# A change to a kernel

A Trainium2 kernel in Tile for eight cores. Each change is traced through the code before it is run; then its result is given, and at the end why.

## The inputs

From the reference program:

~~~python
D_MODEL = 2048
BATCH = 1
SEQ = 256
DEPTH = 2
MLSTM_HEADS = 4
MLSTM_V_DIM = D_MODEL // (2 * MLSTM_HEADS)
MLSTM_QK_DIM = MLSTM_V_DIM // 2
MLSTM_CHUNK = 64
CONV_WIDTH = 4
HEAD_DIM = 64
ATTN_HEADS = D_MODEL // (2 * HEAD_DIM)
KV_HEADS = 4
WINDOW = 128
ATTN_BLOCK = WINDOW
D_FF = 4 * D_MODEL
NORM_EPS = 1e-6
N_MOD = 6
MLSTM_QK_W = MLSTM_HEADS * MLSTM_QK_DIM
MLSTM_V_W = MLSTM_HEADS * MLSTM_V_DIM
ATTN_Q_W = ATTN_HEADS * HEAD_DIM
ATTN_KV_W = KV_HEADS * HEAD_DIM
D_MIX = MLSTM_V_W + ATTN_Q_W
IN_SIZES = (MLSTM_QK_W, MLSTM_QK_W, MLSTM_V_W, MLSTM_V_W, MLSTM_HEADS, MLSTM_HEADS, ATTN_Q_W, ATTN_KV_W, ATTN_KV_W)
D_IN = sum(IN_SIZES)
kernel_name = 'hymba_mlstm_swa_sink_alibi_sandwich_adaln'
_drawn_inputs = setup_float32
def setup_float32(seed: int = 0) -> dict:
    key = jax.random.key(0)
    ks = jax.random.split(key, 24)
    nrm = jax.random.normal
    L = DEPTH
    def gain(k, shape):
        return 1.0 + 0.05 * nrm(k, shape, jnp.float32)
    return {
        'x': nrm(ks[0], (BATCH, SEQ, D_MODEL), jnp.float32),
        'c': nrm(ks[1], (BATCH, D_MODEL), jnp.float32),
        'w_ada': 0.5 * D_MODEL ** -0.5 * nrm(ks[2], (L, D_MODEL, N_MOD * D_MODEL), jnp.float32),
        'b_ada': 0.02 * nrm(ks[3], (L, N_MOD * D_MODEL), jnp.float32),
        'g_pre_mix': gain(ks[4], (L, D_MODEL)),
        'g_post_mix': gain(ks[5], (L, D_MODEL)),
        'g_pre_mlp': gain(ks[6], (L, D_MODEL)),
        'g_post_mlp': gain(ks[7], (L, D_MODEL)),
        'w_in': D_MODEL ** -0.5 * nrm(ks[8], (L, D_MODEL, D_IN), jnp.float32),
        'conv_w': CONV_WIDTH ** -0.5 * nrm(ks[9], (L, CONV_WIDTH, 2 * MLSTM_QK_W), jnp.float32),
        'conv_b': 0.02 * nrm(ks[10], (L, 2 * MLSTM_QK_W), jnp.float32),
        'b_i': 0.1 * nrm(ks[11], (L, MLSTM_HEADS), jnp.float32),
        'b_f': jnp.linspace(3.0, 6.0, MLSTM_HEADS, dtype=jnp.float32)[None, :] + 0.1 * nrm(ks[12], (L, MLSTM_HEADS), jnp.float32),
        'g_mlstm_head': gain(ks[13], (L, MLSTM_HEADS, MLSTM_V_DIM)),
        'g_attn_out': gain(ks[14], (L, ATTN_Q_W)),
        'attn_sinks': 0.5 * nrm(ks[15], (L, ATTN_HEADS), jnp.float32),
        'w_out': D_MIX ** -0.5 * nrm(ks[16], (L, D_MIX, D_MODEL), jnp.float32),
        'w_up': D_MODEL ** -0.5 * nrm(ks[17], (L, D_MODEL, D_FF), jnp.float32),
        'w_down': D_FF ** -0.5 * nrm(ks[18], (L, D_FF, D_MODEL), jnp.float32),
    }
def setup_float32(seed=0):
    import zlib
    import numpy as np
    out = dict(_drawn_inputs(seed))
    spreads = {}
    factors = {'g_post_mlp': 2.854,
     'conv_b': 8.0,
     'b_i': 64.0,
     'g_mlstm_head': 21.615,
     'g_attn_out': 11.638,
     'g_post_mix': 2.751,
     'attn_sinks': 3.57}
    for name, (base, spread) in spreads.items():
        noise = np.random.default_rng([zlib.crc32(name.encode()), seed]).standard_normal(out[name].shape)
        drawn = base * np.exp(spread * noise) if base else spread * noise
        out[name] = jnp.asarray(drawn.astype(out[name].dtype))
    for name, factor in factors.items():
        out[name] = (out[name] * factor).astype(out[name].dtype)
    return out
def setup_inputs():
    return {k: jnp.asarray(v).astype(jnp.bfloat16) for k, v in setup_float32(0).items()}
~~~

## The kernel

This version passes the check below. Parts that the changes do not touch are left out, as marked.

~~~python
import numpy as np
from concourse import mybir
import concourse.bass as bass
BF = mybir.dt.bfloat16
F32 = mybir.dt.float32
ALU = mybir.AluOpType
AF = mybir.ActivationFunctionType
AX = mybir.AxisListType
A8 = ("core_a", "core_b", "hbm")
G8 = [list(range(8))]
NK = 16
EPS = 1e-6
def input_shard_spec():
    return {
        "c": (None, A8),
        "w_ada": (None, A8, None),
        "w_out": (None, None, A8),
        "w_up": (None, None, A8),
        "w_down": (None, A8, None),
        "b_i": (None, ("core_a", "core_b")),
        "b_f": (None, ("core_a", "core_b")),
        "g_mlstm_head": (None, ("core_a", "core_b"), "hbm"),
        "g_attn_out": (None, A8),
        "attn_sinks": (None, A8),
    }
def _tables():
    r = np.arange(128)[:, None].astype(np.float64)
    u = np.arange(256)[None, :].astype(np.float64)
    dist = r + 128 - u
    valid = (dist >= 0) & (dist < 128)
    tab = np.zeros((8, 128, 2, 256), np.float32)
    for core in range(8):
        for j in range(2):
            slope = 2.0 ** (-8.0 * (2 * core + j + 1.0) / 16)
            tab[core, :, j] = np.where(valid, -slope * dist, -1e30)
    sel = np.zeros((8, 5, 128), np.float32)
    for m in range(4):
        sel[2 * m: 2 * m + 2, m] = 1.0 / 256
    sel[:, 4] = 1.0 / 1024
    s = np.arange(128)[:, None]
    t = np.arange(128)[None, :]
    ident = np.eye(128, dtype=np.float32)
    triu = (s <= t).astype(np.float32)
    mask = np.where(s <= t, 0.0, 1e30).astype(np.float32)
    tab = tab.reshape(8, 128, 512)
    bf = mybir.dt.np(BF)
    hi = tab.astype(bf)
    lo = (tab - hi.astype(np.float32)).astype(bf)
    return np.stack([hi, lo], 2), sel, np.concatenate([ident, triu, mask], 1)
LIM = 4
SLACK = 0.25
WARM = (4, 0.1)
class _Plan:
    def __init__(self):
        self.ev, self.procs, self.n = {}, [], 0
        self.free, self.eng = {}, {}
        self.t, self.worked, self.last = 0.0, False, None
        self.dma, self.ends = 0.0, []
        self.phases = 0
        self.done = []
        self.lim = LIM
        self.used = set()
    def op(self, eng, cost):
        if self.last is None:
            dep = 0.0
        elif self.last == eng:
            dep = 0.0 if eng == "PE" else 0.1
        else:
            dep = 0.2 if self.last == "PE" else 0.14
        st = max(self.t + dep, self.eng.get(eng, 0.0))
        self.last = eng
        self.eng[eng] = self.t = st + cost
        self.worked = True
        self.used.add(eng)
    def load(self, us):
        self.dma = max(self.t + 1.0, self.dma) + us
        self.ends.append(self.dma)
        return self.dma + 1.0
    def next_load(self):
        return self.ends[-self.lim] + 1.2 if len(self.ends) >= self.lim else self.t + 0.1
    def send(self, us):
        self.dma = max(self.t + 0.9, self.dma) + us
        return self.dma + 0.6
    def spawn(self, gen, prio=0.0):
        self.procs.append([self.t, prio, self.n, gen, None, False, self.last])
        self.n += 1
    def set(self, name, dt=0.0):
        self.ev[name] = self.t + dt
    def phase(self):
        self.phases += 1
        return -1.0 + 0.01 * self.phases
    def at(self, name, t):
        self.ev[name] = t
    def rel(self, tag):
        self.free[tag].append(self.t)
    def run(self):
        while self.procs:
            ready = []
            for p in self.procs:
                t, w = p[0], p[4]
                if w is not None:
                    if w[0] == "+":
                        if not self.free[w[1:]]:
                            continue
                        t = max(t, min(self.free[w[1:]]))
                    elif w not in self.ev:
                        continue
                    else:
                        t = max(t, self.ev[w])
                ready.append((max(t, self.eng.get("PE", 0.0)) if p[5] else t, p[1], p[2], t, p))
            assert ready, [p[4] for p in self.procs]
            lo = min(ready)[0]
            _, _, _, t, p = min((r[1], r[0], r[2], r[3], r[4]) for r in ready if r[0] <= lo + SLACK)
            w = p[4]
            if w is not None and w[0] == "+":
                f = self.free[w[1:]]
                f.remove(min(f))
            p[4] = None
            self.cur = p
            self.t, self.worked, self.last = t, False, p[6]
            self.used = set()
            try:
                r = next(p[3])
            except StopIteration:
                self.procs.remove(p)
                continue
            p[6] = self.last
            p[5] = self.used == {"PE"} or (p[5] and not self.used)
            if isinstance(r, str):
                p[0], p[4] = self.t, r
            elif isinstance(r, list):
                p[0] = max(self.t, r[0])
            elif isinstance(r, tuple):
                p[0] = self.t
            else:
                p[0] = self.t + (r if r > 2.0 or not self.worked else 0.0)
class _Eng:
    def __init__(self, plan, eng, kind):
        self._plan, self._eng, self._kind = plan, eng, kind
    def __getattr__(self, name):
        f = getattr(self._eng, name)
        if name in ("partition_id", "snap", "dma_start", "preload_act_table_set"):
            return f
        def call(*a, **k):
            out = k.get("out", a[0] if a else None)
            n = 1
            for d in out.shape[1:]:
# ... lines 148 to 150 left out
            if kind == "PE":
                rhs = k.get("rhs", None)
                if rhs is None:
                    c = 0.066 * (out.shape[-1] + 63) / 128
                else:
                    m = 1
                    for d in rhs.shape[1:]:
                        m *= d
                    c = max(0.026, m * 0.00052 * (4 if rhs.dtype == F32 else 1))
            elif kind == "ACT":
                c = 0.13 + n * 0.00072
            elif kind == "DVE":
                if name == "tensor_reduce":
                    n = 1
                    for d in k["in_"].shape[1:]:
                        n *= d
                fast = all(x.dtype == BF for x in srcs if len(x.shape) > 1 and x.shape[-1] > 2) and out.dtype == BF
                c = 0.07 + n * (0.0065 if name == "reciprocal" else 0.00052 if fast else 0.00104)
            else:
                c = 0.1 + n * 0.0021
            self._plan.op(kind, c)
            return f(*a, **k)
        return call
def kernel(tc, ins, outs):
    ET = mybir.EngineType
    with tc.manual_schedule(engines={ET.PE, ET.Activation, ET.DVE, ET.SP}):
        _body(tc, ins, outs)
def _body(tc, ins, outs):
    nc = tc.nc
    plan = _Plan()
    V, S = _Eng(plan, nc.vector, "DVE"), _Eng(plan, nc.scalar, "ACT")
    PE, GP, SP = _Eng(plan, nc.tensor, "PE"), _Eng(plan, nc.gpsimd, "Pool"), nc.sync
# ... lines 183 to 202 left out
    RING = 22
    plan.free = {"mx": [0.0] * 7, "ring": [0.0] * RING}
    bulk = []
    def load(out, in_):
        i = SP.dma_start(out=out, in_=in_)
        if len(bulk) >= plan.lim:
            tc.add_manual_dep(i.ins, bulk[-plan.lim].ins.name,
                              mybir.DependencyInfo(mybir.DependencyClass.Sync, mybir.DependencyReason.DATA),
                              reason="throttle")
        bulk.append(i)
    xown = [ap_.tile([16, 2048], BF, name=f"xown{h}", tag=f"rmix{h}") for h in range(2)]
    consts = cp.tile([128, 384], F32, name="consts")
    rowsc = cp.tile([2, 128], BF, name="rowsc")
    rows1a = cp.tile([32, 128], BF, name="rows1a")
    rows1b = cp.tile([96, 128], BF, name="rows1b")
    rows2 = cp.tile([20, 128], BF, name="rows2")
    rowsb = [cp.tile([96, 128], BF, name=f"rowsb{l}") for l in range(2)]
    convb = cp.tile([1, 2, 2, 128], BF, name="convb")
    tab = cp.tile([128, 2, 512], BF, name="tab")
    sel = cp.tile([8, 5, 128], F32, name="sel")
    gb = cp.tile([128, 2, 2], BF, name="gb")
    snk = cp.tile([128, 2, 2], BF, name="snk")
# ... lines 225 to 228 left out
    def grow(t, nm):
        GP.dma_start(out=t, in_=ins[nm].rearrange("l (k p) -> (l k) p", p=128))
    def brow(l):
        GP.dma_start(out=rowsb[l][:], in_=ins["b_ada"][l].rearrange("(k p) -> k p", p=128))
# ... lines 233 to 248 left out
    RATE = 0.36
    def ld(us, *pieces):
        for out, in_ in pieces:
            load(out, in_)
            d = plan.load(us / len(pieces))
            yield [plan.next_load()]
        return d
    def loader():
        yield 1.5
        def ring(shape, name):
            return wp.tile(shape, BF, name=name, tag="ring", bufs=RING)
        def adas(l, i0, i1):
            src = ins["w_ada"][l].rearrange("(k p) c -> p k c", p=128)
            for i in range(2 * i0, 2 * i1):
                yield "+ring"
                t = ring([128, 2, 1024], f"ada{l}_{i}")
                d = yield from ld(1.58, *((t[:, k, :], src[:, k, 1024 * i:1024 * i + 1024]) for k in range(2)))
                ada[(l, i)] = t
                plan.at(f"ada{l}_{i}", d)
        def win(l):
            if l:
                yield "m1done"
            src = ins["w_in"][l].rearrange("(k p) c -> p k c", p=128)
            r = W[("in", l)] = {}
            n = wp.tile([128, 16, 264], BF, name=f"wn{l}", tag="wn")
            g8 = wp.tile([128, 16, 2, 4], BF, name=f"wg{l}", tag="wg")
            def cols(nms):
                for nm in nms:
                    off, idx = {"q": (0, head), "k": (512, head), "a": (3080, pid), "o": (2048, pid)}[nm]
                    t = wp.tile([128, 16, 128], BF, name=f"w{nm}{l}", tag=f"w{nm}")
                    d = yield from ld(2.9, *((t[:, k:k + 4, :], src[:, k:k + 4, bass.ds(idx * 128 + off, 128)])
                                             for k in (0, 4, 8, 12)))
                    r[nm] = t
                    plan.at(f"w{nm}{l}", d)
            d = yield from ld(0.9, (g8[:].rearrange("p k a b -> p k (a b)"), src[:, :, 3072:3080]))
            for a, off, w, us in ((192, head * 64 + 4104, 64, 1.5), (128, head * 64 + 4360, 64, 1.5),
                                  (0, pid * 128 + 1024, 128, 2.9)):
                st = 4 if w == 128 else 8
                d = yield from ld(us, *((n[:, k:k + st, a:a + w], src[:, k:k + st, bass.ds(off, w)])
                                        for k in range(0, 16, st)))
            r["n"] = n
            r["g"] = g8
            plan.at(f"wn{l}", d)
            yield from cols("qkao")
        def wout(l):
            r = W[("out", l)] = []
            src = ins["w_out"][l].rearrange("(k p) c -> p k c", p=128)
            for k in (1, 0):
                yield "+ring"
                t = ring([128, 8, 256], f"wout{l}_{k}")
                d = yield from ld(1.6, *((t[:, j:j + 4, :], src[:, 8 * k + j:8 * k + j + 4, :]) for j in (0, 4)))
                r.insert(0, t)
                plan.at(f"wout{l}_{k}", d)
        def up(l):
            r = W[("up", l)] = []
            src = ins["w_up"][l].rearrange("(k p) c -> p k c", p=128)
            for i in range(8):
                yield "+ring"
                r.append(ring([128, 2, 1024], f"up{l}_{i}"))
                d = yield from ld(1.6, *((r[-1][:, j, :], src[:, 2 * i + j, :]) for j in range(2)))
                plan.at(f"up{l}_{i}", d)
        def down(l):
            r = W[("down", l)] = []
            src = ins["w_down"][l].rearrange("(k p) c -> p k c", p=128)
            for i in range(8):
                yield "+ring"
                r.append(ring([128, 2048], f"dn{l}_{i}"))
                d = yield from ld(1.6, *((r[-1][:, j:j + 1024], src[:, i, j:j + 1024]) for j in (0, 1024)))
                plan.at(f"dn{l}_{i}", d)
        def weave(main, extra, every):
            n = 0
            done = False
            for d in main:
                yield d
                if isinstance(d, str):
                    continue
                n += 1
                while n % every == 0 and not done:
                    try:
                        e = next(extra)
                    except StopIteration:
                        done = True
                        break
                    yield e
                    if not isinstance(e, str):
                        break
            yield from extra
        def chain(*g):
            for x in g:
                yield from x
        yield from adas(0, 0, 2)
        SP.dma_start(out=tab[:], in_=d_tab[bass.ds(pid, 1)].rearrange("a p b f -> (a p) b f"))
        yield from win(0)
        SP.dma_start(out=sel[:], in_=d_sel[:, :, :])
        yield from adas(0, 2, 4)
        yield from weave(chain(wout(0), up(0)), adas(0, 4, 5), 1)
        yield from down(0)
        yield from adas(0, 5, 6)
        yield from adas(1, 0, 5)
        yield from win(1)
        plan.lim = LIM - 1
        yield from chain(wout(1), up(1))
        yield from weave(down(1), adas(1, 5, 6), 2)
    ident = consts[:, 0:128]
    triu = consts[:, 128:256]
    mask = consts[:, 256:384]
    identb = cp.tile([128, 128], BF, name="identb")
    onesf = cp.tile([128, 128], F32, name="onesf")
    V.memset(onesf[:], 1.0)
    onesb = cp.tile([128, 128], BF, name="onesb")
    V.memset(onesb[:], 1.0)
    epst = cp.tile([128, 1], F32, name="epst")
    V.memset(epst[:], EPS)
    zcol = cp.tile([128, 1], F32, name="zcol")
    V.memset(zcol[:], 0.0)
    onet = cp.tile([128, 1], F32, name="onet")
    V.memset(onet[:], 1.0)
    raw = cp.tile([128, 2, 260], BF, name="raw")
    kq = cp.tile([128, 2, 256], BF, name="kq")
    vm = cp.tile([128, 2, 128], BF, name="vm")
    vz = cp.tile([128, 2, 2, 192], BF, name="vz")
    kaT = cp.tile([128, 256], BF, name="kaT")
    qz = [cp.tile([128, 2, 128], BF, name=f"qz{h}") for h in range(2)]
    V.memset(raw[:], 0.0)
    V.memset(vz[:], 0.0)
    vf = vz[:].rearrange("p b j c -> p b (j c)")
    for h in range(2):
        V.memset(qz[h][:], 0.0)
    lf = cp.tile([128, 2], F32, name="lf")
    gcl = cp.tile([128, 2], F32, name="gcl")
    Mb = [cp.tile([128, 128], F32, name=f"Mb{h}") for h in range(2)]
    gbf = cp.tile([128, 2, 2], F32, name="gbf")
    nsnk = cp.tile([128, 2, 2], F32, name="nsnk")
    cols2 = cp.tile([128, 20], F32, name="cols2")
    cact = cp.tile([128, 2], BF, name="cact")
    mods = [cp.tile([128, 6, 16], F32, name=f"mod{l}") for l in range(2)]
    bada = [cp.tile([128, 96], F32, name=f"bada{l}") for l in range(2)]
    gcol = cp.tile([128, 4, 2, 16], F32, name="gcol")
    diag = [[cp.tile([128, 4, 128], BF, name=f"dg{l}{j}") for j in range(2)] for l in range(2)]
    prod = [cp.tile([128, 4, 16, 16], BF, name=f"prod{h}") for h in range(2)]
    xT = [cp.tile([128, 16, 16], F32, name=f"xT{h}") for h in range(2)]
    S1a = [cp.tile([128, 16], F32, name=f"S1a{l}") for l in range(2)]
    S1m = [cp.tile([128, 16], F32, name=f"S1m{l}") for l in range(2)]
    Ga = [cp.tile([128, 16], F32, name=f"Ga{l}") for l in range(2)]
    Gm = [cp.tile([128, 16], F32, name=f"Gm{l}") for l in range(2)]
    V.tensor_copy(identb[:], ident)
    def rstd(out, in_, n, tmp):
        S.activation(out=tmp, in_=in_, func=AF.Ln, scale=1.0 / n, bias=epst[0:in_.shape[0], 0:1])
        S.activation(out=out, in_=tmp, func=AF.Exp, scale=-0.5)
    def sigmoid(out, xm, tmp):
        S.activation(out=tmp, in_=xm, func=AF.Exp, scale=-1.0)
        S.activation(out=tmp, in_=tmp, func=AF.Ln, bias=onet[:, 0:1])
        S.activation(out=out, in_=tmp, func=AF.Exp, scale=-1.0)
    def exchange(out, in_, stream, us, **kw):
        with tc.collective(replica_groups=G8, shared_outs=[out], sems=1, stream=stream) as cc:
            inc = cc.remote_dma_broadcast_einops(out, in_, remote_sem=cc.sems[0], **kw)
            cc.wait_inc(cc.sems[0], inc, acquire=[out])
        return [plan.send(us)]
    def pre_c():
        yield 2.5
        yield "+mx"
        p = px.tile([128, 2], BF, name="p2c", tag="mx")
        PE.transpose(p[:], rowsc[:], identb[0:2, 0:2])
        yield 0.3
        ccol = cp.tile([128, 2], F32, name="ccol")
        V.tensor_copy(ccol[:], p[:])
        plan.rel("mx")
        cs = cp.tile([128, 2], F32, name="cs")
        V.tensor_scalar(out=cs[:], in0=ccol[:], scalar1=-40.0, scalar2=None, op0=ALU.max)
        yield 0.3
        sigmoid(cs[:], cs[:], cs[:])
        yield 1.0
        V.tensor_tensor(out=cact[:], in0=ccol[:], in1=cs[:], op=ALU.mult)
        plan.set("cact", 0.2)
    def pre_a():
        yield 7.0
        yield "+mx"
        p = px.tile([128, 32], BF, name="pg0", tag="mx")
        PE.transpose(p[:], rows1a[:], identb[0:32, 0:32])
        yield "+mx"
        p2 = px.tile([128, 96], BF, name="pba0", tag="mx")
        PE.transpose(p2[:], rowsb[0][:], identb[0:96, 0:96])
        yield 0.3
        V.tensor_copy(gcol[:, 0].rearrange("p b c -> p (b c)"), p[:])
        V.tensor_copy(bada[0][:], p2[:])
        plan.rel("mx")
        plan.rel("mx")
    def pre_b():
        yield 18.5
        yield "+mx"
        p = px.tile([128, 20], BF, name="p2", tag="mx")
        PE.transpose(p[:], rows2[:], identb[0:20, 0:20])
        yield 0.3
        V.tensor_copy(cols2[:], p[:])
        plan.rel("mx")
        V.tensor_copy(gbf[:], gb[:].rearrange("p j l -> p l j"))
        V.tensor_scalar(out=nsnk[:], in0=snk[:], scalar1=-1.0, scalar2=None, op0=ALU.mult)
        for l in range(2):
            yield 0.5
            for j in range(2):
                for w in range(4):
                    c = 8 * j + 4 * l + w
                    (V if l == 0 else GP).tensor_scalar(
                        out=diag[l][j][:, w, :], in0=identb[:], scalar1=cols2[:, c:c + 1],
                        scalar2=None, op0=ALU.mult)
                yield 0.6
            if l == 0:
                grow(rows1b[0:32, :], "g_post_mix")
                grow(rows1b[32:64, :], "g_pre_mlp")
                grow(rows1b[64:96, :], "g_post_mlp")
                brow(1)
                plan.set("rows1b", 8.0)
        yield "rows1b"
        yield "+mx"
        pt = px.tile([128, 96], BF, name="pg", tag="mx")
        PE.transpose(pt[:], rows1b[:], identb[0:96, 0:96])
        yield "+mx"
        p2 = px.tile([128, 96], BF, name="pba1", tag="mx")
        PE.transpose(p2[:], rowsb[1][:], identb[0:96, 0:96])
        yield 0.3
        V.tensor_copy(gcol[:, 1:4].rearrange("p a b c -> p (a b c)"), pt[:])
        V.tensor_copy(bada[1][:], p2[:])
        plan.rel("mx")
        plan.rel("mx")
        plan.set("gcol")
    def der_scale(dst, l, i, g):
        V.scalar_tensor_tensor(out=dst[:], in0=mods[l][:, i, :], scalar=1.0, in1=gcol[:, g, l, :],
                               op0=ALU.add, op1=ALU.mult)
    def der_gate(dst, l, i, g):
        V.tensor_tensor(out=dst[:], in0=mods[l][:, i, :], in1=gcol[:, g, l, :], op=ALU.mult)
    def mod_group(*chunks):
        n = 16 * len(chunks)
        l0, i0 = chunks[0]
        tag = f"{l0}_{i0}"
        pm = None
        for q, (l, i) in enumerate(chunks):
            for half in range(2):
                yield f"ada{l}_{2 * i + half}"
                w = ada[(l, 2 * i + half)]
                if pm is None:
                    yield "+mx"
                    pm = px.tile([128, 96], F32, name=f"pm{tag}", tag="mx")
                for c in range(8):
                    o = 16 * q + 8 * half + c
                    for k in range(2):
                        mm(pm[:, o:o + 1], lhsT=w[:, k, 128 * c:128 * c + 128], rhs=cact[:, k:k + 1],
                           start=k == 0, stop=k == 1)
                yield (0.42,)
                plan.rel("ring")
        snd = sp.tile([128, 64], F32, name=f"ms{tag}", tag="msnd")
        V.tensor_copy(snd[:, 0:n], pm[:, 0:n])
        plan.rel("mx")
        rcvt = cp.tile([128, 8, 64], F32, name=f"mr{tag}", tag="mr")
        rcv = rcvt[:].rearrange("p r f -> p (r f)")[:, 0:8 * n].rearrange("p (r f) -> p r f", r=8)
        yield exchange(rcv, snd[:, 0:n], "M", 0.0114 * n, repeat="R p f -> S p R f")
        for q, (l, i) in enumerate(chunks):
            m = mods[l][:, i, :]
            V.tensor_reduce(out=m, in_=rcv[:, :, 16 * q:16 * q + 16].rearrange("p r f -> p f r"), axis=AX.X, op=ALU.add)
            V.tensor_tensor(out=m, in0=m, in1=bada[l][:, 16 * i:16 * i + 16], op=ALU.add)
        for l, i in chunks:
            if (l, i) == (0, 2) or (l, i) == (1, 0):
                yield "gcol"
            if i == 1:
                der_scale(S1a[l], l, 1, 0)
            elif i == 2:
                der_gate(Ga[l], l, 2, 1)
            elif i == 4:
                der_scale(S1m[l], l, 4, 2)
            elif i == 5:
                der_gate(Gm[l], l, 5, 3)
            plan.set(f"mod{l}_{i}", 0.2)
    def modproc():
        yield "cact"
        yield from mod_group((0, 0), (0, 1))
        yield from mod_group((0, 2), (0, 3), (0, 4))
        yield from mod_group((0, 5), (1, 0), (1, 1))
        yield from mod_group((1, 2), (1, 3), (1, 4))
        yield from mod_group((1, 5))
    def pre_h(h, out):
        yield 3.0 + 0.8 * h
        yield "+mx"
        po = px.tile([128, 16, 16], BF, name=f"po{h}", tag="mx")
        for k in range(16):
            PE.transpose(po[:, k, :], xown[h][:, 128 * k:128 * k + 128], identb[0:16, 0:16])
        yield 1.0
        V.tensor_copy(xT[h][:], po[:])
        plan.rel("mx")
        yield 0.5
        yield from prenorm(0, h, S1a[0], mods[0][:, 0, :], "mod0_1", out)
    PN = 1.06
    SUB = (-1.5, -0.5)
    def mixer(l, h, hk, out):
        st = "AB"[h]
        L = f"{l}{h}"
        pt = {}
        T = {}
        plan.cur[1] = plan.phase()
        def tpart(i):
            nm = "qkao"[i]
            yield f"w{nm}{l}"
            w = W[("in", l)][nm]
            if i != 1:
                yield "+mx"
                pt[i] = px.tile([128, 2 if i == 0 else 1, 128], F32, name=f"pt{i}{L}", tag="mx")
            po = pt[0][:, 1, :] if i == 1 else pt[i][:, 0, :]
            for k0 in (0, 8):
                for k in range(k0, k0 + 8):
                    mm(po, lhsT=w[:, k, :], rhs=hk(k), start=k == 0, stop=k == NK - 1)
                yield (PN / 2,)
        def npart(hn):
            yield f"wn{l}"
            w = W[("in", l)]["n"]
            if not h:
                V.tensor_copy(w[:, :, 256:258].unsqueeze(3), W[("in", l)]["g"][:, :, :, bass.ds(vhead, 1)])
                yield 0.1
            yield "+mx"
            pn = T["pn"] = px.tile([128, 264], F32, name=f"pn{L}", tag="mx")
            for k0 in (0, 8):
                for k in range(k0, k0 + 8):
                    mm(pn[:, 0:258], lhsT=hn(k), rhs=w[:, k, 0:258], start=k == 0, stop=k == NK - 1)
                yield (PN,)
            T["pn_left"] = 2
            plan.spawn(gates(), SUB[h])
            plan.spawn(nat(), SUB[h])
        def used(key):
            T[key] -= 1
            if not T[key]:
                plan.rel("mx")
        def gates():
            pn = T["pn"]
            z = sp.tile([128, 8], F32, name=f"gz{h}")
            yield 0.3
            V.tensor_tensor(out=z[:, 0:2], in0=pn[:, 256:258], in1=gbf[:, l, :], op=ALU.add)
            used("pn_left")
            yield 0.3
            S.activation(out=z[:, 2:3], in_=z[:, 1:2], func=AF.Abs)
            S.activation(out=z[:, 3:4], in_=z[:, 2:3], func=AF.Exp, scale=-1.0)
            S.activation(out=z[:, 4:5], in_=z[:, 3:4], func=AF.Ln, bias=onet[:, 0:1])
            yield 1.0
            V.scalar_tensor_tensor(out=lf[:, h:h + 1], in0=z[:, 1:2], scalar=0.0, in1=z[:, 4:5],
                                   op0=ALU.min, op1=ALU.subtract)
            lfb = sp.tile([128, 2, 128], F32, name=f"lfb{h}")
            V.tensor_copy(lfb[:, 0, :], lf[:, h:h + 1].to_broadcast([128, 128]))
            if h:
                V.tensor_copy(lfb[:, 1, :], lf[:, 0:1].to_broadcast([128, 128]))
            yield 0.4
            yield "+mx"
            pg = px.tile([128, 3, 128], F32, name=f"pgt{L}", tag="mx")
            mm(pg[:, 0, 0:1], lhsT=triu, rhs=lf[:, h:h + 1], start=True, stop=h == 0)
            if h:
                mm(pg[:, 0, 0:1], lhsT=onesf[:], rhs=lf[:, 0:1], start=False, stop=True)
            mm(pg[:, 1, :], lhsT=lfb[:, 0, :], rhs=triu, start=True, stop=h == 0)
            if h:
                mm(pg[:, 1, :], lhsT=lfb[:, 1, :], rhs=onesf[:], start=False, stop=True)
            yield 0.5
            V.tensor_tensor(out=gcl[:, h:h + 1], in0=z[:, 0:1], in1=pg[:, 0, 0:1], op=ALU.subtract)
            gbc = sp.tile([128, 128], F32, name=f"gbc{h}")
            V.tensor_copy(gbc[:], gcl[:, h:h + 1].to_broadcast([128, 128]))
            yield 0.5
            mm(pg[:, 2, :], lhsT=gbc[:], rhs=ident, start=True, stop=True)
            yield 0.5
            V.tensor_tensor_scan(out=Mb[h][:], data0=pg[:, 2, :], data1=zcol[:].to_broadcast([128, 128]),
                                 initial=0.0 if h == 0 else Mb[0][:, 127:128], op0=ALU.max, op1=ALU.max)
            E = T["E"] = sp.tile([128, 2, 128], F32, name=f"E{h}", tag=f"u{h}")
            dd = sp.tile([128, 128], F32, name=f"dd{h}", tag=f"dd{h}")
            V.scalar_tensor_tensor(out=dd[:], in0=Mb[h][:], scalar=gcl[:, h:h + 1], in1=mask,
                                   op0=ALU.subtract, op1=ALU.max)
            em = T["em"] = sp.tile([128, 128], F32, name=f"em{h}")
            V.tensor_tensor(out=em[:], in0=pg[:, 1, :], in1=Mb[h][:], op=ALU.add)
            plan.rel("mx")
            yield 1.2
            S.activation(out=E[:, h, :], in_=dd[:], func=AF.Exp, scale=-1.0)
            if h:
                S.activation(out=E[:, 0, :], in_=Mb[h][:], func=AF.Exp, scale=-1.0, bias=gcl[:, 0:1])
            S.activation(out=em[:], in_=em[:], func=AF.Exp, scale=-1.0)
            plan.set(f"E{L}", 0.7)
        def nat():
            pn = T["pn"]
            yield 0.3
            kan = sp.tile([128, 2, 64], BF, name=f"kan{h}")
            V.tensor_copy(kan[:], pn[:, 192:256].unsqueeze(1).to_broadcast([128, 2, 64]))
            S.copy(vm[:, h, :], pn[:, 0:128])
            yield 0.4
            yield "+mx"
            pk = px.tile([128, 128], BF, name=f"pk{L}", tag="mx")
            PE.transpose(pk[:], kan[:].rearrange("p a b -> p (a b)"), identb[:])
            S.copy(vz[:, h, :, 0:64], pn[:, 128:192].unsqueeze(1).to_broadcast([128, 2, 64]))
            used("pn_left")
            yield 0.4
            S.copy(kaT[:, 128 * h:128 * h + 128], pk[:])
            plan.rel("mx")
            plan.set(f"kaT{L}", 0.3)
        def conv():
            yield 0.2
            S.copy(raw[:, :, 3 + 128 * h: 131 + 128 * h], pt[0][:])
            plan.rel("mx")
            yield 0.5
            yield "+mx"
            pc = px.tile([128, 2, 128], F32, name=f"pc{L}", tag="mx")
            for j in range(2):
                for i in range(4):
                    mm(pc[:, j, :], lhsT=diag[l][j][:, i, :], rhs=raw[:, j, 128 * h + i:128 * h + i + 128],
                       start=i == 0, stop=False)
                mm(pc[:, j, :], lhsT=convb[:, j, l, :], rhs=onesb[0:1, :], start=False, stop=True)
            yield 0.8
            xm = sp.tile([128, 2, 128], F32, name=f"xm{h}")
            V.tensor_scalar(out=xm[:], in0=pc[:], scalar1=-40.0, scalar2=None, op0=ALU.max)
            yield 0.4
            sigmoid(xm[:], xm[:], xm[:])
            yield 1.2
            V.tensor_tensor(out=kq[:, :, 128 * h:128 * h + 128], in0=pc[:], in1=xm[:], op=ALU.mult)
            plan.rel("mx")
            yield 0.6
            yield "+mx"
            pS = px.tile([128, 2, 128], F32, name=f"pS{L}", tag="mx")
            for b in range(h + 1):
                mm(pS[:, b, :], lhsT=kq[:, 1, 128 * b:128 * b + 128],
                   rhs=kq[:, 0, 128 * h:128 * h + 128], start=True, stop=True)
            yield 0.3
            yield f"E{L}"
            E, em = T["E"], T["em"]
            Pt = sp.tile([128, 2, 128], BF, name=f"Ptm{h}")
            V.scalar_tensor_tensor(out=Pt[:, 0:h + 1, :], in0=pS[:, 0:h + 1, :], scalar=128.0 ** -0.5,
                                   in1=E[:, 0:h + 1, :], op0=ALU.mult, op1=ALU.mult)
            plan.rel("mx")
            yield 0.5
            yield "+mx"
            pnd = px.tile([128, 2, 128], F32, name=f"pnd{L}", tag="mx")
            for i in (1, 0):
                for b in range(h + 1):
                    mm(pnd[:, i, :], lhsT=onesb[:] if i else vm[:, b, :], rhs=Pt[:, b, :],
                       start=b == 0, stop=b == h)
            yield 0.4
            dn = sp.tile([128, 128], F32, name=f"dn{h}", tag=f"dd{h}")
            S.activation(out=dn[:], in_=pnd[:, 1, :], func=AF.Abs)
            yield 0.3
            V.tensor_tensor(out=dn[:], in0=dn[:], in1=em[:], op=ALU.max)
            rc = sp.tile([128, 128], F32, name=f"rc{h}")
            yield 0.1
            S.activation(out=rc[:], in_=dn[:], func=AF.Ln)
            S.activation(out=rc[:], in_=rc[:], func=AF.Exp, scale=-1.0)
            yield 0.1
            hr = T["hr"] = sp.tile([128, 128], F32, name=f"hr{h}")
            V.tensor_tensor(out=hr[:], in0=pnd[:, 0, :], in1=rc[:], op=ALU.mult)
            plan.rel("mx")
            yield 1.5
            S.activation(out=T["sq"][:, 0, :], in_=hr[:], func=AF.Square)
            plan.set(f"hr{L}", 0.3)
        def attn():
            yield 0.1
            for j in range(2):
                S.activation(out=qz[h][64 * j:64 * j + 64, j, :], in_=pt[2][64 * j:64 * j + 64, 0, :],
                             func=AF.Copy, scale=0.125)
            plan.rel("mx")
            yield 0.5
            yield f"kaT{L}"
            nk = 128 * (h + 1)
            yield "+mx"
            ps = px.tile([128, 2, 256], F32, name=f"ps{L}", tag="mx")
# ... lines 708 to 713 left out
            mx = sp.tile([128, 8, 2], F32, name=f"mxs{h}")
            V.tensor_reduce(out=mx[:, 0, :], in_=ps[:, :, 0:nk], axis=AX.X, op=ALU.max)
            V.scalar_tensor_tensor(out=mx[:, 2, :], in0=mx[:, 0, :], scalar=-1.0, in1=nsnk[:, l, :],
                                   op0=ALU.mult, op1=ALU.min)
            V.tensor_tensor(out=mx[:, 3, :], in0=mx[:, 2, :], in1=nsnk[:, l, :], op=ALU.subtract)
            yield 1.5
            pr = sp.tile([128, 2, 256], BF, name=f"pr{h}")
# ... lines 721 to 733 left out
            pp = px.tile([128, 2, 2, 128], BF, name=f"pp{L}", tag="mx")
# ... lines 735 to 738 left out
            prT = sp.tile([128, 2, 2, 128], BF, name=f"prT{h}")
# ... lines 740 to 743 left out
            pa = px.tile([128, 128], F32, name=f"pa{L}", tag="mx")
# ... lines 745 to 752 left out
            plan.rel("mx")
            plan.set(f"att{L}", 0.4)
        def ogate():
            yield 0.1
            og = T["og"] = sp.tile([128, 128], F32, name=f"og{h}")
            V.tensor_scalar(out=og[:], in0=pt[3][:, 0, :], scalar1=-40.0, scalar2=None, op0=ALU.max)
            plan.rel("mx")
            yield 1.0
            sigmoid(og[:], og[:], og[:])
            plan.set(f"og{L}", 0.9)
        T["sq"] = sp.tile([128, 2, 128], BF, name=f"sqm{h}")
        T["mix"] = sp.tile([128, 2, 128], BF, name=f"mix{h}")
        t_h = plan.t
        hc = ap_.tile([128, 16, 128], BF, name=f"hc{h}", tag=f"bufx{h}")
# ... lines 767 to 770 left out
        def hn(k):
            return hc[:, k, :]
        yield 0.9
        yield from npart(hn)
# ... lines 775 to 780 left out
        if h and l == 0:
            plan.set("m1done")
        plan.spawn(ogate(), SUB[h])
        plan.cur[1] = -1.6 + 0.1 * h
# ... lines 785 to 791 left out
        pst = px.tile([1, 256], F32, name=f"pst{L}", tag="mx")
        mm(pst[:], lhsT=onesb[:, 0:1], rhs=sq[:].rearrange("p a b -> p (a b)"), start=True, stop=True)
        yield 0.3
        sst = sp.tile([1, 256], F32, name=f"sst{h}")
        S.copy(sst[:], pst[:])
        plan.rel("mx")
        rst = cp.tile([8, 256], F32, name=f"rst{L}", tag=f"rst{h}")
        rmix = ap_.tile([128, 8, 2, 128], BF, name=f"rmix{L}", tag=f"rmix{h}")
# ... lines 800 to 811 left out
        pr4 = px.tile([128, 4, 128], F32, name=f"pr4{L}", tag="mx")
        yield "+mx"
        pr1 = px.tile([128, 128], F32, name=f"pr1{L}", tag="mx")
# ... lines 815 to 818 left out
        rs = sp.tile([128, 5, 128], F32, name=f"rsm{h}", tag=f"t5_{h}")
        rsb = sp.tile([128, 5, 128], BF, name=f"rsb{h}")
# ... lines 821 to 835 left out
        for c in range(2):
            yield "+mx"
            po.append(px.tile([128, 128], F32, name=f"pwo{c}{L}", tag="mx"))
# ... lines 839 to 848 left out
        ys = sp.tile([128, 8, 2, 16], BF, name=f"ys{h}")
        for c in range(2):
            (V.tensor_copy if c else S.copy)(ys[:, :, c, :], po[c][:].rearrange("p (s t) -> p s t", s=8))
            plan.rel("mx")
        yr = cp.tile([128, 8, 32], BF, name=f"yr{L}", tag=f"yr{h}")
# ... lines 854 to 856 left out
    def freed(key, n):
        users[key] = users.get(key, 0) + 1
        if users[key] == 2:
            for _ in range(n):
                plan.rel("ring")
    def bk(t):
        return t.unsqueeze(2).to_broadcast([128, 16, 16])
    def bt(t):
        return t.unsqueeze(1).to_broadcast([128, 16, 16])
    def sums(h, n):
        yield "+mx"
        ps = px.tile([128, n, 16], F32, name=f"pq{n}", tag="mx")
        for k in range(16):
            mm(ps[:], lhsT=onesb[:], rhs=prod[h][:, 4 - n:4, k, :], start=k == 0, stop=k == 15)
        yield 0.5
        return ps
    def send_h(l, h, xs, rs2, sh, out):
        V.tensor_tensor(out=xs, in0=xs, in1=bt(rs2), op=ALU.mult)
        hb = sp.tile([128, 16, 16], BF, name=f"hb{h}")
        V.tensor_tensor(out=hb[:], in0=xs, in1=bk(sh), op=ALU.add)
        rh = ap_.tile([128, 8, 256], BF, name=f"rh{l}{h}", tag=f"bufh{h}")
        yield exchange(rh[:], hb[:].rearrange("p k t -> p (k t)"), "AB"[h], 1.46, repeat="R p f -> S p R f")
        v = rh[:].rearrange("p r (k t) -> p r k t", k=16)
        def f(k):
            return v[:, :, k, :]
        f.full = v
        out.append(f)
    def post(l, h, y, G, S1, sh, gev, hev, out, psum=False):
        y3 = y.rearrange("p (k t) -> p k t", k=16)
        S.activation(out=prod[h][:, 0 if S1 is not None else 3], in_=y3, func=AF.Square)
        yield gev
        u = sp.tile([128, 16, 16], F32, name=f"u{h}", tag=f"u{h}")
# ... lines 889 to 894 left out
        yield 0.1
        n = 1 if S1 is None else 4
        ps = yield from sums(h, n)
        r = sp.tile([128, 6, 16], F32, name=f"rr{h}")
# ... lines 899 to 912 left out
        if S1 is None:
            return
        yield hev
        V.tensor_tensor(out=u[:], in0=xT[h][:], in1=bk(S1[:]), op=ALU.mult)
        yield from send_h(l, h, u[:], r[:, 5, :], sh, out)
        S.activation(out=prod[h][:, 3], in_=xT[h][:], func=AF.Square)
    def prenorm(l, h, S1, sh, hev, out):
        S.activation(out=prod[h][:, 3], in_=xT[h][:], func=AF.Square)
        yield 0.1
        ps = yield from sums(h, 1)
        r = sp.tile([128, 6, 16], F32, name=f"rr{h}")
        rstd(r[:, 5, :], ps[:, 0, :], 2048.0, r[:, 4, :])
        plan.rel("mx")
        yield hev
        u = sp.tile([128, 16, 16], F32, name=f"u{h}", tag=f"u{h}")
        V.tensor_tensor(out=u[:], in0=xT[h][:], in1=bk(S1[:]), op=ALU.mult)
        yield from send_h(l, h, u[:], r[:, 5, :], sh, out)
    def relu2(l, h, g, pu, uT):
        rl = sp.tile([128, 4, 128], F32, name=f"rl{h}", tag=f"t5_{h}")
        V.tensor_scalar(out=rl[:], in0=pu[:], scalar1=0.0, scalar2=None, op0=ALU.max)
        plan.rel("mx")
        yield 0.01
        S.activation(out=uT[:, 4 * g:4 * g + 4, :], in_=rl[:], func=AF.Square)
        plan.set(f"uT{l}{h}{g}", 0.14)
    def evac(l, h, g, pd, ys):
        (V.tensor_copy if g % 2 else S.copy)(
            ys[:, :, 4 * g:4 * g + 4, :].rearrange("p s c t -> p c s t"),
            pd[:].rearrange("p c (s t) -> p c s t", s=8))
        plan.rel("mx")
        plan.set(f"yd{l}{h}{g}")
        yield 0.1
    def mlp(l, h, hk, out):
        st = "AB"[h]
        plan.cur[1] = plan.phase()
        yield f"up{l}_0"
        up, dn = W[("up", l)], None
        uT = ap_.tile([128, 8, 128], BF, name=f"uT{l}{h}", tag=f"uT{h}")
        for g in range(2):
            yield "+mx"
            pu = px.tile([128, 4, 128], F32, name=f"pu{l}{h}{g}", tag="mx")
# ... lines 953 to 965 left out
        ys = ap_.tile([128, 8, 16, 16], BF, name=f"yd{l}{h}", tag=f"rmix{h}")
        for g in range(4):
            yield "+mx"
            pd = px.tile([128, 4, 128], F32, name=f"pd{l}{h}{g}", tag="mx")
# ... lines 970 to 983 left out
        yr = ap_.tile([128, 8, 256], BF, name=f"ydr{l}{h}", tag=f"bufx{h}")
        yield exchange(yr[:], ys[:].rearrange("p s c t -> p s (c t)"), st + "d", 1.46, rearrange="R p S f -> S p R f")
        plan.cur[1] = -1.6 + 0.1 * h
        yield "+mx"
        py = px.tile([128, 256], F32, name=f"py{l}{h}", tag="mx")
# ... lines 989 to 992 left out
    def half(h):
        hk = []
        yield from pre_h(h, hk)
        for l in range(2):
# ... lines 997 to 1000 left out
            if l == 0:
                yield from post(l, h, y2[0], Gm[0], S1a[1], mods[1][:, 0, :], "mod0_5", "mod1_1", hk, True)
            else:
                yield from post(l, h, y2[0], Gm[1], None, None, "mod1_5", None, None, True)
        xb = sp.tile([128, 16, 16], BF, name=f"xb{h}")
        V.tensor_copy(xb[:], xT[h][:])
        yield 0.4
        of = ap_.tile([16, 2048], BF, name=f"of{h}", tag=f"bufh{h}")
        for q in range(2):
            yield "+mx"
            pf = px.tile([16, 8, 128], BF, name=f"pf{h}{q}", tag="mx")
            for k in range(8):
                PE.transpose(pf[:, k, :], xb[:, 8 * q + k, :], identb[:])
            yield 0.6
            (V.tensor_copy if q else S.copy)(of[:, 1024 * q:1024 * q + 1024], pf[:].rearrange("p k t -> p (k t)"))
            plan.rel("mx")
        og_ = ap_.tile([128, 2048], BF, name=f"og{h}", tag=f"bufx{h}")
# ... lines 1018 to 1020 left out
    def keep_warm():
        junk = pz.tile([128, 128], F32, name="junk")
        yield 3.0
        while len(plan.done) < 2:
            for _ in range(WARM[0]):
                mm(junk[:], lhsT=identb[:], rhs=identb[:], start=True, stop=True)
            yield (0.0,)
            yield WARM[1]
# ... lines 1029 to 1039 left out
~~~

## The check

Each version is built for the chip and then run in the instruction-level simulator with its race detector on. The run must end, and the outputs must be finite and agree with the reference within bounds. A version can fail by a data race, a semaphore race, a deadlock, NaN or inf, wrong values, a read of memory that it has not written, or a refusal by the build. The simulator fills memory that was never written with NaN and refuses most reads of bytes that still belong to an earlier tile. Tile gives a tile its slot at its first write; tiles of one tag take their slots in the order in which the code first writes them, while other ready work may be reordered; a deadlock over slots is found when the kernel is built.

## Change 1, to the kernel above

~~~diff
--- before.py
+++ after.py
@@ -58,7 +58,7 @@
         self.dma, self.ends = 0.0, []
         self.phases = 0
         self.done = []
-        self.lim = LIM
+        self.lim, self.lat = LIM, 1.0
         self.used = set()
     def op(self, eng, cost):
         if self.last is None:
@@ -73,11 +73,11 @@
         self.worked = True
         self.used.add(eng)
     def load(self, us):
-        self.dma = max(self.t + 1.0, self.dma) + us
+        self.dma = max(self.t + 0.7, self.dma) + us
         self.ends.append(self.dma)
-        return self.dma + 1.0
+        return self.dma + self.lat
     def next_load(self):
-        return self.ends[-self.lim] + 1.2 if len(self.ends) >= self.lim else self.t + 0.1
+        return self.ends[-self.lim] + 1.0 if len(self.ends) >= self.lim else self.t + 0.1
     def send(self, us):
         self.dma = max(self.t + 0.9, self.dma) + us
         return self.dma + 0.6
@@ -340,6 +340,7 @@
         SP.dma_start(out=tab[:], in_=d_tab[bass.ds(pid, 1)].rearrange("a p b f -> (a p) b f"))
         yield from win(0)
         SP.dma_start(out=sel[:], in_=d_sel[:, :, :])
+        plan.lat = -1.5
         yield from adas(0, 2, 4)
         yield from weave(chain(wout(0), up(0)), adas(0, 4, 5), 1)
         yield from down(0)
@@ -434,7 +435,7 @@
         plan.rel("mx")
         plan.rel("mx")
     def pre_b():
-        yield 18.5
+        yield 17.5
         yield "+mx"
         p = px.tile([128, 20], BF, name="p2", tag="mx")
         PE.transpose(p[:], rows2[:], identb[0:20, 0:20])
@@ -443,6 +444,7 @@
         plan.rel("mx")
         V.tensor_copy(gbf[:], gb[:].rearrange("p j l -> p l j"))
         V.tensor_scalar(out=nsnk[:], in0=snk[:], scalar1=-1.0, scalar2=None, op0=ALU.mult)
+        plan.set("gbf", 0.1)
         for l in range(2):
             yield 0.5
             for j in range(2):
@@ -452,6 +454,7 @@
                         out=diag[l][j][:, w, :], in0=identb[:], scalar1=cols2[:, c:c + 1],
                         scalar2=None, op0=ALU.mult)
                 yield 0.6
+            plan.set(f"diag{l}", 0.1)
             if l == 0:
                 grow(rows1b[0:32, :], "g_post_mix")
                 grow(rows1b[32:64, :], "g_pre_mlp")
@@ -578,6 +581,7 @@
             pn = T["pn"]
             z = sp.tile([128, 8], F32, name=f"gz{h}")
             yield 0.3
+            yield "gbf"
             V.tensor_tensor(out=z[:, 0:2], in0=pn[:, 256:258], in1=gbf[:, l, :], op=ALU.add)
             used("pn_left")
             yield 0.3
@@ -643,6 +647,7 @@
             S.copy(raw[:, :, 3 + 128 * h: 131 + 128 * h], pt[0][:])
             plan.rel("mx")
             yield 0.5
+            yield f"diag{l}"
             yield "+mx"
             pc = px.tile([128, 2, 128], F32, name=f"pc{L}", tag="mx")
             for j in range(2):
~~~

### Trace

1. The hunks in order.
 - `_Plan.__init__`: adds the Python attribute `lat`, 1.0.
 - `load`/`next_load`: the model start becomes `self.t + 0.7`, the returned time `self.dma + self.lat`, the throttle guess `+ 1.0`.
 - Loader: `plan.lat = -1.5` after `win(0)`.
 - `pre_b`: starts at 17.5 instead of 18.5; publishes `gbf` after writing the tiles `gbf` and `nsnk`, and `diag0`/`diag1` after each `diag[l]`.
 - `gates`: waits for `gbf` before reading `gbf[:, l, :]`, while its `pn` holds a slot of tag `mx`.
 - `conv`: waits for `diag{l}` before `+mx` and `pc`.
 No tile, shape, bank, tag or engine operand is new.

2. What the model's numbers control. `_Plan.run` picks the generator to advance, so they set the order in which instructions are written. They issue no semaphore waits. Under `manual_schedule` that order holds for PE, Activation, DVE and SP, and Tile derives waits from each tile's recorded accesses. A wrong estimate therefore costs only stalls as long as it does not change the written order of accesses that share a tile or a slot, such as a read against its producer.

3. Does `lat = -1.5` let a matmul be written before its weight DMA? In `adas`, `yield from ld(...)` calls `load(out, in_)` for both pieces, then `ada[(l, i)] = t`, then `plan.at(f"ada{l}_{i}", d)`. The event name is absent from `ev` until both DMAs are written. `run` skips a process whose name is absent, and otherwise takes `max(t, self.ev[w])`, so a past time resumes it later in the written sequence. `wout`, `up`, `down` and `cols` also call `plan.at` after the pieces; `win` does so after `r["n"]` and `r["g"]`. PE may block on a DMA in flight, but Tile's read-after-write wait covers the bytes.

4. Can PE blocking earlier form a cycle? Each ring DMA needs an old slot's readers. `yield "+ring"` passes only after `plan.rel("ring")`, and `mod_group` calls that after the matmuls on the tile are written. The throttle edge goes from `bulk[-plan.lim]`, an earlier DMA, to the new one. So the new DMA waits only on instructions written before it, and a matmul waits only on earlier DMAs. The written order is acyclic on the four scheduled engines. `RING = 22` and the load order are unchanged.

5. Load times by hand. Counted from the spawns, the first piece starts at 1.5: `dma = 2.2 + 0.79 = 2.99`. Eight pieces of 0.79 end near 8.5, so `ada0_3` is at about 9.5. With `lim` 4, `ends[-4] + 1.0 + 0.7` lies below `ends[-4] + 3 * 0.79 = 2.37`, so the rate still binds. Then, counting the loads alone, 0.9 + 1.5 + 1.5 + 2.9 puts `wn0` near 16.3; q, k, a and o, at 2.9 each, give about 19.2, 22.1, 25.0 and 27.9; the sends booked on the same `dma` make these later. The last load of `down(1)`, with `lat` -1.5, publishes 1.5 before its modelled end, but after its DMA is written.

6. First read of `gbf`. `npart` cannot start before 16.3; 16 matmuls of 258 columns cost 16 * 0.134 = 2.1, so `gates` arrives no earlier than about 18.8. `pre_b` writes `gbf` around 18. Even if that order flips, `yield "gbf"` stands before the read and `plan.set("gbf", 0.1)` after the write. At l = 1 the name is still in `ev`, so the wait falls through.

7. Could the new wait hold `mx` slots until the model asserts? `pn` of each half is at most two of the seven, `pm` in `mod_group` one more. `pS` would add two, but `conv` reaches it only after `diag0`, itself after `gbf`. `conv` released `pt[0]` before `yield f"diag{l}"`. `nat` may hold `pk` only briefly, and `tpart`'s accumulators go to `conv`, `attn` and `ogate`. `pre_b` needs a single slot at 17.5, before the q weights publish at 19.2 or later, so it gets one. No process that `pre_b` needs waits for `gbf` or `diag`.

8. `diag`. l = 0 is written on DVE, l = 1 through `GP.tensor_scalar` on SBUF bf16, legal for Pool. `plan.set(f"diag{l}", 0.1)` follows the eight writes of each l, before the `rows1b` wait. `conv` for l = 0 needs k, at 22.1 or later, `diag0` is near 20 to 21. For l = 1 the wait names `diag1`. Pool's real delay is covered by Tile's dependency on the tile.

9. `nsnk` has no event of its own in `attn`; is it read too early? `attn` needs the a weights, at 25.0 or later, while `nsnk` is written in the same step as `gbf`, near 18. Some of `attn` is left out, but the printed read `in1=nsnk[:, l, :]` comes after that point. Moving `pre_b` forward widens the gap.

10. `pre_b` at 17.5 reads `rows2`, `gb` and `snk`. Their DMAs are in left-out lines; a DMA written earlier is waited for by Tile whatever the guessed time. `identb` is written in the body before the generators.

11. Modulation reads. `S1a[0]` uses `gcol[:, 0]` and `bada[0]` from `pre_a` near 7.5, against 9.5 plus an exchange. `(0, 2)` still yields `gcol`; the later l = 1 groups run in the same sequential `modproc`, so `bada[1]` is written by then.

12. Second-half reads of first-half state (among them `lf[:, 0:1]`, `gcl[:, 0:1]`, `Mb[0]`, `raw` columns 128 to 130, `kq` block 0) rely on half 0 running ahead. If both halves woke together on `gbf` or `diag`, `SUB = (-1.5, -0.5)` picks half 0 within the slack. By steps 6 and 8 no such shared stall is expected. At l = 1 the earlier weight events wake half 0 first by `plan.phase()`.

13. Exchange order. The model reads no core id, so all eight cores write the same sequence on streams M, A and B; the collective's own waits stay. No semaphore count or increment changes.

14. Weighing. No step reached a fault. The riskiest new behaviour is early publication under `lat = -1.5`, closed by `plan.at` following `ld` and by the tracked DMA dependency; next is the cross-half order of step 12. The forecast is that the version passes.

Verdict before the run: it passes the check (chance of passing: 86 in 100).

### Result

The version passed the check.

## Why change 1 passed

A near version read memory that it had not written, or went out of bounds:

~~~text
concourse.bass_interp.WorkerFailure: Worker process crashed during simulation: 1 (exit code 1), 2 (exit code 1), 3 (exit code 1), 4 (exit code 1), 5 (exit code 1), 6 (exit code 1), 7 (exit code 1), 8 (exit code 1)
Worker 1 raised RuntimeError: Attempt to read data for sbuf tensor gbf_178 (id: 37) accessed memory that's uninitialized
(The other workers' errors are in this exception's `raised`, and on stderr.)
~~~

From that version to this one:

~~~diff
--- before.py
+++ after.py
@@ -436,5 +436,5 @@
         plan.rel("mx")
     def pre_b():
-        yield 18.5
+        yield 17.5
         yield "+mx"
         p = px.tile([128, 20], BF, name="p2", tag="mx")
@@ -445,4 +445,5 @@
         V.tensor_copy(gbf[:], gb[:].rearrange("p j l -> p l j"))
         V.tensor_scalar(out=nsnk[:], in0=snk[:], scalar1=-1.0, scalar2=None, op0=ALU.mult)
+        plan.set("gbf", 0.1)
         for l in range(2):
             yield 0.5
@@ -454,4 +455,5 @@
                         scalar2=None, op0=ALU.mult)
                 yield 0.6
+            plan.set(f"diag{l}", 0.1)
             if l == 0:
                 grow(rows1b[0:32, :], "g_post_mix")
@@ -580,4 +582,5 @@
             z = sp.tile([128, 8], F32, name=f"gz{h}")
             yield 0.3
+            yield "gbf"
             V.tensor_tensor(out=z[:, 0:2], in0=pn[:, 256:258], in1=gbf[:, l, :], op=ALU.add)
             used("pn_left")
@@ -645,4 +648,5 @@
             plan.rel("mx")
             yield 0.5
+            yield f"diag{l}"
             yield "+mx"
             pc = px.tile([128, 2, 128], F32, name=f"pc{L}", tag="mx")
~~~

The weak place is the small tile `gbf`. `pre_b` writes it and `gates` reads it. A time model in the code decides which is written first, and Tile can order a read only after a write that already stands in the program.

The faster load model moves `wn0` to about 16.3. The two yields of `PN` span 16 matmuls of about 0.134. `npart` multiplies `hc`, a copy of `hk`, which arrives in the model only near 18.3; with these matmuls, the copy of the gate columns, the hand-overs between engines and the `yield 0.3`, the read in `gates` becomes ready only after 21. With `pre_b` at `yield 18.5`, its transpose and copies alone would put the `gbf` write near 19.0. But durations alone do not order the two: `run` picks by ready time, which after a step on PE alone is at least PE's own time, and, within `SLACK`, by priority, where `pre_b` has 1.0 and goes after the mixers' matmuls and after `gates` with `SUB[h]`. The near version has exactly that start and no event. All eight workers crashed, and the one error printed, from worker 1, names `gbf_178` as uninitialized: there a read stood before the write in `pre_b`. The message names the tile, not the reading instruction; the only read of `gbf` in the printed code is the one in `gates`.

Here `yield "gbf"` stands before the read, and `plan.set("gbf", 0.1)` stands after the write. `run` skips a process whose event name is absent, so the read cannot be written first whatever the estimates say. `yield 17.5` also moves the write to about 18.0. The kernel before the change had only the guessed times, `18.5` against slower loads, to keep that order.

The rule comes from the code and the message. No chip run is shown.

The trace in hindsight. Step 6 decided it: it sets about 18.8 against about 18 and then closes the order with the event. Its 18.8 is only a lower bound, as it leaves out the exchange that brings `hk` and the hand-overs between engines (after 21), which does not change its conclusion. Step 2 gives the rule.

Two steps contain false words. Step 4: "passes only after `plan.rel("ring")`" is wrong, as `plan.free` starts with `[0.0] * RING`, so the first 22 takes need no release. Step 13: "on streams M, A and B" is incomplete, as `mlp` also exchanges on `st + "d"`, giving Ad and Bd. Neither changes the result.

Step 14 ranks early publication under `lat = -1.5` as riskiest; the near version's run shows that, without the event, the `gbf` read was the place that failed.

Steps 9, 10 and 12 lean partly on left-out lines: the rest of `attn`, the small DMAs, and how `conv` is spawned. The pass settles steps 7 and 12 for this schedule in the simulator.

To carry over. When a change retunes the time estimates that set the written order of instructions, check each small tile that was ordered only by a guessed delay: unless a traced margin or another event already keeps the order, its reader must wait for an event that is set after the write.
